# A change to a kernel

A Trainium2 kernel in Tile for eight cores. Each change is traced through the code before it is run; then its result is given, and at the end why.

## The inputs

From the reference program:

~~~python
D_MODEL = 1024
BATCH = 1
SEQ = 512
DEPTH = 1
N_ATTN_HEADS = 8
HEAD_DIM = 64
ATTN_WIDTH = N_ATTN_HEADS * HEAD_DIM
MOBA_BLOCK = 256
MOBA_TOPK = 3
MOBA_Q_BLOCK = 64
N_SGU_GROUPS = 8
SGU_GROUP_DIM = 64
SGU_WIDTH = N_SGU_GROUPS * SGU_GROUP_DIM
SGU_CHUNK = 128
D_FF = 2816
CONV_WIDTH = 3
N_MOD = 6
EPS = 1e-6
IN_WIDTH = 3 * ATTN_WIDTH + 2 * SGU_WIDTH + 2 * D_MODEL
kernel_name = 'hybrid_moba_gmlp_convffn_adaln'
_drawn_inputs = setup_float32
def setup_float32(seed: int = 0) -> dict:
    key = jax.random.key(0)
    ks = jax.random.split(key, 18)
    def nrm(k, shape, scale):
        return jax.random.normal(k, shape, jnp.float32) * scale
    L = DEPTH
    return {
        'x': nrm(ks[0], (BATCH, SEQ, D_MODEL), 1.0),
        'c': nrm(ks[1], (BATCH, D_MODEL), 1.0),
        'w_mod': nrm(ks[2], (L, D_MODEL, N_MOD * D_MODEL), 0.5 * D_MODEL ** -0.5),
        'b_mod': nrm(ks[3], (L, N_MOD * D_MODEL), 0.02),
        'g_mix': 1.0 + nrm(ks[4], (L, D_MODEL), 0.05),
        'w_in': nrm(ks[5], (L, D_MODEL, IN_WIDTH), D_MODEL ** -0.5),
        'g_sgu': 1.0 + nrm(ks[6], (L, SGU_WIDTH), 0.05),
        'w_sgu_s': nrm(ks[7], (L, N_SGU_GROUPS, SGU_CHUNK, SGU_CHUNK), SGU_CHUNK ** -0.5),
        'b_sgu_s': 1.0 + nrm(ks[8], (L, N_SGU_GROUPS, SGU_CHUNK), 0.1),
        'w_attn_br': nrm(ks[9], (L, ATTN_WIDTH, D_MODEL), ATTN_WIDTH ** -0.5),
        'w_sgu_br': nrm(ks[10], (L, SGU_WIDTH, D_MODEL), SGU_WIDTH ** -0.5),
        'w_out': nrm(ks[11], (L, D_MODEL, D_MODEL), D_MODEL ** -0.5),
        'g_ffn': 1.0 + nrm(ks[12], (L, D_MODEL), 0.05),
        'w_up': nrm(ks[13], (L, D_MODEL, 2 * D_FF), D_MODEL ** -0.5),
        'w_conv': nrm(ks[14], (L, CONV_WIDTH, 2 * D_FF), CONV_WIDTH ** -0.5),
        'b_conv': nrm(ks[15], (L, 2 * D_FF), 0.02),
        'w_down': nrm(ks[16], (L, D_FF, D_MODEL), D_FF ** -0.5),
        'g_final': 1.0 + nrm(ks[17], (D_MODEL,), 0.05),
    }
def setup_float32(seed=0):
    import zlib
    import numpy as np
    out = dict(_drawn_inputs(seed))
    spreads = {}
    factors = {'b_mod': 2.904,
     'g_mix': 6.102,
     'g_sgu': 8.0,
     'b_sgu_s': 5.113,
     'g_ffn': 4.069,
     'b_conv': 8.0}
    for name, (base, spread) in spreads.items():
        noise = np.random.default_rng([zlib.crc32(name.encode()), seed]).standard_normal(out[name].shape)
        drawn = base * np.exp(spread * noise) if base else spread * noise
        out[name] = jnp.asarray(drawn.astype(out[name].dtype))
    for name, factor in factors.items():
        out[name] = (out[name] * factor).astype(out[name].dtype)
    return out
def setup_inputs():
    return {k: jnp.asarray(v).astype(jnp.bfloat16) for k, v in setup_float32(0).items()}
~~~

## The kernel

This version passes the check below. Lines that stand in the diff are not repeated here, as marked.

~~~python
import concourse.bass as bass
from concourse.libnrt import PhysicalAddress, get_dma_mask_from_physical, logical_to_physical_core_id
from concourse import mybir
BF = mybir.dt.bfloat16
F32 = mybir.dt.float32
ACT = mybir.ActivationFunctionType
ALU = mybir.AluOpType
AX = mybir.AxisListType
SEQ8 = ("core_a", "core_b", "hbm")
EPS = 1e-6
NEG = -1e30
SYNC = mybir.DependencyInfo(mybir.DependencyClass.Sync, mybir.DependencyReason.DATA)
BLK = [(0, 128), (128, 128), (256, 96)]
def input_shard_spec():
    return {
        "x": (None, SEQ8, None),
# ... lines 17 to 22 stand in the diff
    }
def kernel(tc, ins, outs):
    nc = tc.nc
    V, S, G, T, P = nc.vector, nc.scalar, nc.gpsimd, nc.tensor, nc.sync
    x, c, w_mod, b_mod, g_mix = ins["x"], ins["c"], ins["w_mod"], ins["b_mod"], ins["g_mix"]
    w_in, g_sgu, w_sgu, b_sgu = ins["w_in"], ins["g_sgu"], ins["w_sgu_s"], ins["b_sgu_s"]
    w_ab, w_sb, w_out, g_ffn = ins["w_attn_br"], ins["w_sgu_br"], ins["w_out"], ins["g_ffn"]
    w_up, w_conv, b_conv, w_down, g_fin = ins["w_up"], ins["w_conv"], ins["b_conv"], ins["w_down"], ins["g_final"]
    out = outs[0]
# ... lines 32 to 42 stand in the diff
        tc.add_manual_dep(load.ins, inst.ins.name, SYNC, reason="keep the DMA queues free for the exchange")
        return load
    c_sb = sb([128, 1], BF, "c_sb")
    x_sb = sb([64, 1024], BF, "x_sb")
    wmod = sb([128, 6144], BF, "wmod")
    vec_sb = sb([48, 128], BF, "vec_sb")
    gmx_sb = sb([8, 128], BF, "gmx_sb")
    gff_sb = sb([8, 128], BF, "gff_sb")
    win = sb([128, 8, 576], BF, "win")
    P.dma_start(out=x_sb[:], in_=x[0, :, :])
    S.dma_start(out=c_sb[:], in_=c[0, :].rearrange("(p o) -> p o", o=1))
    S.preload_act_table(ACT.Abs_reciprocal_sqrt)
    P.dma_start(out=wmod[:, 0:2048], in_=w_mod[0, :, 0:2048])
    S.dma_start(out=vec_sb[:], in_=b_mod[0, :].rearrange("(j p) -> j p", p=128))
    pid = nc.sync.partition_id()
    def load_win(dst, col, n):
        return P.dma_start(out=win[:, :, dst:dst + n],
                           in_=w_in[0, :, bass.ds(pid * n + col, n)].rearrange("(c p) n -> p c n", p=128))
    load_win(0, 0, 64)
    load_win(64, 512, 64)
    P.dma_start(out=gmx_sb[:], in_=g_mix[0, :].rearrange("(j p) -> j p", p=128))
    idf = sb([128, 128], F32, "idf")
    idb = sb([128, 128], BF, "idb")
    ones = sb([128, 128], BF, "ones")
# ... lines 67 to 72 stand in the diff
    vaug = sb([128, 4, 65], BF, "vaug")
    m16 = sb([128, 16], F32, "m16")
    esel = sb([128, 2, 32], BF, "esel")
    pair = sb([128, 128], F32, "pair")
    G.memset(idf[:], 0.0)
    G.affine_select(out=idf[:], in_=idf[:], compare_op=ALU.not_equal, fill=1.0, base=0, pattern=[[-1, 128]], channel_multiplier=1)
    V.memset(zer[:], 0.0)
    V.memset(ones[:], 1.0)
    V.memset(mhalf[:], -0.5)
    V.memset(epsT[:], EPS)
    G.memset(mskN[:], 0.0)
# ... lines 84 to 89 stand in the diff
            T.matmul(pwm[:], lhsT=zer[:, 0:128], rhs=zer[:], start=True, stop=True, skip_group_check=True)
    modA_s = sb([128, 16], F32, "modA_s"); modA_d = sb([128, 8, 16], F32, "modA_d")
    modM_s = sb([128, 8], F32, "modM_s"); modM_d = sb([128, 8, 8], F32, "modM_d")
    modF_s = sb([128, 16], F32, "modF_s"); modF_d = sb([128, 8, 16], F32, "modF_d")
    modG_s = sb([1, 1024], BF, "modG_s"); modG_d = sb([8, 1024], BF, "modG_d")
# ... lines 95 to 102 stand in the diff
    y_d = [sb([128, 1024], BF, f"y_d{i}") for i in range(4)]
    o_s = [sb([128, 256], BF, f"o_s{i}") for i in range(2)]
    o_d = [sb([128, 8, 256], BF, f"o_d{i}") for i in range(2)]
# ... lines 106 to 113 stand in the diff
        inc = cc.remote_dma_broadcast_einops(d, s, remote_sem=sem, repeat=pat)
        cc.wait_inc(sem, inc, acquire=[d])
    def a2a(d, s, pat="R p (S s) -> S p R s"):
        sem = cc.sems[nsem[0]]; nsem[0] += 1
        inc = cc.remote_dma_broadcast_einops(d, s, remote_sem=sem, rearrange=pat)
        cc.wait_inc(sem, inc, acquire=[d])
    sqx = sb([64, 1024], BF, "sqx"); ssx = sb([64, 2], F32, "ssx"); rsx = sb([64, 1], F32, "rsx")
    tnh = sb([128, 1], F32, "tnh"); chalf = sb([128, 1], F32, "chalf"); cact = sb([128, 1], BF, "cact")
    warm(9)
    V.tensor_scalar(chalf[:], c_sb[:], 0.5, None, ALU.mult)
    V.scalar_tensor_tensor(sqx[:, 512:1024], x_sb[:, 512:1024], 1.0 / 1024, x_sb[:, 512:1024], ALU.mult, ALU.mult, accum_out=ssx[:, 1:2])
    S.activation(sqx[:, 0:512], x_sb[:, 0:512], ACT.Square, scale=1.0 / 32, accum_out=ssx[:, 0:1])
    ssq = sb([64, 1], F32, "ssq")
    V.tensor_tensor(ssq[:], ssx[:, 0:1], ssx[:, 1:2], ALU.add)
    V.tensor_copy(idb[:], idf[:])
    S.activation(rsx[:], ssq[:], ACT.Abs_reciprocal_sqrt, bias=epsT[0:64])
# ... lines 130 to 137 stand in the diff
        return pm
    vec = sb([128, 56], F32, "vec")
    b8 = sb([128, 48], F32, "b8")
    vt = ps(BF)
    T.transpose(vt[:, 0:48], vec_sb[:], idb[0:48, 0:48])
    pt = [ps(BF) for _ in range(2)]
    for h in range(2):
        V.tensor_scalar(xn[:, 512 * h:512 * h + 512], x_sb[:, 512 * h:512 * h + 512], rsx[:], None, ALU.mult)
        for k in range(4):
            kk = 4 * h + k
            T.transpose(pt[h][:, k * 64:k * 64 + 64], xn[:, kk * 128:kk * 128 + 128], idb[0:64, 0:64])
    warm(2)
    V.tensor_copy(xn_s[0][:], pt[0][:, 0:256])
    last_xn = V.tensor_copy(xn_s[1][:], pt[1][:, 0:256])
    V.scalar_tensor_tensor(cact[:], tnh[:], 1.0, chalf[:], ALU.add, ALU.mult)
    V.tensor_copy(vec[:, 0:48], vt[:, 0:48])
    V.tensor_scalar(b8[:], vec[:, 0:48], 0.125, None, ALU.mult)
    pmA = mod_mm(0, 16)
    last_modA = V.tensor_tensor(modA_s[:], pmA[:, 0:16], b8[:, 0:16], ALU.add)
    gather(xn_d[0][:], xn_s[0][:])
    gather(modA_d[:], modA_s[:])
# ... lines 159 to 174 stand in the diff
    P.dma_start(out=wsg[:], in_=w_sgu[0, 0, :, :])
    P.dma_start(out=bsg[:], in_=b_sgu[0, 0, :].rearrange("(p o) -> p o", o=1))
# ... lines 177 to 188 stand in the diff
    pg1 = ps(BF)
    T.transpose(pg1[:, 0:8], gmx_sb[:], idb[0:8, 0:8])
    V.tensor_copy(vec[:, 48:56], pg1[:, 0:8])
    xT = sb([128, 8, 64], F32, "xT")
    S.activation(xT[:].rearrange("p a b -> p (a b)"), pt2[:, 0:512], ACT.Copy)
    V.memset(qT[64:128, :], 0.0)
    V.memset(kT[64:128, :], 0.0)
    V.memset(vaug[:], 1.0)
    V.tensor_reduce(mA[:], modA_d[:].rearrange("p r f -> p f r"), AX.X, ALU.add)
    A1 = sb([128, 8], F32, "A1")
    V.scalar_tensor_tensor(A1[:], mA[:, 8:16], 1.0, vec[:, 48:56], ALU.add, ALU.mult)
    hT = sb([128, 8, 512], BF, "hT")
    for k in range(8):
        xnv = xn_d[k // 4][:].rearrange("p r (c s) -> p c r s", c=4)[:, k % 4]
        hk = hT[:, k].rearrange("p (r s) -> p r s", r=8)
        if k in (2, 5):
            S.activation(hk, xnv, ACT.Identity, scale=A1[:, k:k + 1], bias=mA[:, k:k + 1])
# ... lines 206 to 212 stand in the diff
    S.activation(qT[0:64, :], pq[0:64, :], ACT.Copy, scale=0.125)
    V.tensor_copy(kT[0:64, :], pk[64:128, :])
    def nat(p, t, w, c0, n, st):
        for k in range(8):
            T.matmul(p[:, w:w + n], lhsT=hT[:, k, t * 128:t * 128 + 128], rhs=win[:, k, c0:c0 + n],
                     start=(k == 0 and st), stop=(k == 7), skip_group_check=True)
    gvu = sb([128, 4, 128], F32, "gvu")
# ... lines 220 to 313 stand in the diff
    V.tensor_reduce(pair[:, 0:32], idf[:].rearrange("p (r i) -> p i r", i=32), AX.X, ALU.add)
    for u in range(2):
# ... lines 316 to 378 stand in the diff
    for h, hs in enumerate(halves):
# ... lines 380 to 398 stand in the diff
    for h in range(2):
        T.matmul(pgb[h][:], lhsT=ones[0:8, :], rhs=modG_d[:, 512 * h:512 * h + 512], start=True, stop=True)
    warm(5)
    rs2 = sb([128, 64], F32, "rs2")
    S.activation(rs2[:], pss[:, 0:64], ACT.Abs_reciprocal_sqrt, scale=1.0 / 1024, bias=epsT[:])
    S.preload_act_table(ACT.Silu)
    h2t = sb([128, 8, 64], F32, "h2t")
    for qd in range(4):
        hs = slice(2 * qd, 2 * qd + 2)
        if qd % 2 == 0:
            V.tensor_tensor(x2A[:, halves[qd // 2]], x2[:, halves[qd // 2]], bc4(A2, halves[qd // 2]), ALU.mult)
        V.tensor_tensor(h2t[:, hs], x2A[:, hs], rs2[:].unsqueeze(1).broadcast_to([128, 2, 64]), ALU.mult)
        last_h2 = V.tensor_tensor(h2_s[qd][:].rearrange("p (c s) -> p c s", c=2), h2t[:, hs],
                                  bc4(mF, hs), ALU.add)
        gather(h2_d[qd][:], h2_s[qd][:])
    gate(P.dma_start(out=wdn[:, 0:2], in_=w_down[0, 0:256, :].rearrange("(b p) n -> p b n", p=128)), last_h2)
# ... lines 415 to 422 stand in the diff
        n = BLK[b][1]
        V.tensor_tensor(wdg[0:n, b], wdn[0:n, b], gbc[0:n], ALU.mult)
    hv = [h2_d[h][:].rearrange("p r (c s) -> p c r s", c=2) for h in range(4)]
    ff = [sb([128, 512], BF, f"ff{b}") for b in range(3)]
    ta = [[sb([128, 512], F32, f"t{b}{g}") for g in range(2)] for b in range(2)]
    sl = [sb([128, 512], F32, f"sl{b}") for b in range(2)]
    def up(pu, b, g, ks):
        o, n = BLK[b]
        for k in ks:
            T.matmul(pu[0:n], lhsT=wup[:, k, 352 * g + o:352 * g + o + n], rhs=hv[k // 2][:, k % 2], start=(k == 0), stop=(k == 7))
    def conv(pu, b, g):
        o, n = BLK[b]
        tt = ta[b % 2][g]
        w = lambda i: cvT[0:n, b, 4 * g + i:4 * g + i + 1]
        S.activation(tt[0:n], pu[0:n], ACT.Identity, scale=w(2), bias=w(3))
        V.scalar_tensor_tensor(tt[0:n, 1:], pu[0:n, 0:511], w(1), tt[0:n, 1:], ALU.mult, ALU.add)
        V.scalar_tensor_tensor(tt[0:n, 2:], pu[0:n, 0:510], w(0), tt[0:n, 2:], ALU.mult, ALU.add)
    def glu(b):
        n = BLK[b][1]
        S.activation(sl[b % 2][0:n], ta[b % 2][0][0:n], ACT.Silu)
        rows = lambda a: a.rearrange("p (r t i) -> p r t i", t=4, i=16)
        (V if b == 2 else G).tensor_tensor(ff[b][0:n].rearrange("p (t r i) -> p r t i", t=4, i=16), rows(sl[b % 2][0:n]), rows(ta[b % 2][1][0:n]), ALU.mult)
    for b in range(3):
        pus = [ps() for _ in range(2)]
        if b == 0:
            for qd in range(4):
                for g in range(2):
                    up(pus[g], b, g, (2 * qd, 2 * qd + 1))
        for g in range(2):
            if b:
                up(pus[g], b, g, range(8))
            conv(pus[g], b, g)
            if g == 1 - b // 2:
                fold_gate(b)
        glu(b)
    S.preload_act_table(ACT.Abs_reciprocal_sqrt)
    def down(py, t, h, bs):
        for b in bs:
            n = BLK[b][1]
            T.matmul(py[:], lhsT=ff[b][0:n, 128 * t:128 * t + 128],
                     rhs=wdg[0:n, b, 512 * h:512 * h + 512], start=(b == 0), stop=(b == 2))
    order = [(t, h) for t in range(4) for h in range(2)]
    pys = {}
    for t, h in order[0:6]:
        pys[t, h] = ps()
        down(pys[t, h], t, h, (0, 1))
    pF = []
    def residual(a):
        pF.append(ps())
        for cb in range(8):
            hp = 32 * (cb // 2)
            T.matmul(pF[a][hp:hp + 32, (cb % 2) * 128:(cb % 2) * 128 + 128], lhsT=x2[:, cb, 32 * a:32 * a + 32], rhs=idf[:],
                     start=(cb % 2 == 0), stop=False, skip_group_check=True)
    residual(0)
    for t, h in order:
        if (t, h) not in pys:
            pys[t, h] = ps()
            down(pys[t, h], t, h, (0, 1))
        down(pys[t, h], t, h, (2,))
        dst = y_s[t][:, 512 * h:512 * h + 512]
        if h:
            V.tensor_copy(dst, pys[t, h][:])
        else:
            S.activation(dst, pys[t, h][:], ACT.Copy)
        if h:
            a2a(y_d[t][:], y_s[t][:], "R (S i) f -> S (R i) f")
    rs3 = [sb([128, 1], F32, f"rs3{a}") for a in range(2)]
    ss3 = [sb([128, 1], F32, f"ss3{a}") for a in range(2)]
    sq3 = sb([128, 256], BF, "sq3")
    residual(1)
    for a in range(2):
        for u in range(2):
            for q in range(4):
                T.matmul(pF[a][32 * q:32 * q + 32, 0:256], lhsT=esel[:, u], rhs=y_d[2 * a + u][:, 256 * q:256 * q + 256],
                         start=False, stop=(u == 1), skip_group_check=True)
        S.activation(sq3[:], pF[a][:, 0:256], ACT.Square, accum_out=ss3[a][:])
        pz = ps()
        T.matmul(pz[:, 0:1], lhsT=pair[:], rhs=ss3[a][:], start=True, stop=True)
        S.activation(rs3[a][:], pz[:, 0:1], ACT.Abs_reciprocal_sqrt, scale=1.0 / 1024, bias=epsT[:])
        V.scalar_tensor_tensor(o_s[a][:], pF[a][:, 0:256], rs3[a][:], gfb[:], ALU.mult, ALU.mult)
    def route(arm, a, b):
        base = arm.logical - arm.logical % 8
        src, dst = (logical_to_physical_core_id(base + q, arm.node_id_4) for q in (a, b))
        mask = get_dma_mask_from_physical(src, dst)
        return PhysicalAddress.from_phys(dst, node_id=arm.node_id_4), mask, bin(mask).count("1")
    osem = cc.sems[nsem[0]:nsem[0] + 2]
    for arm in tc.SwitchCoreId([E.Pool], n=128):
        r = arm.logical % 8
        to, mask, _ = route(arm, r, 0)
        for j in range(2):
            cc.remote_dma(o_d[j][:, r], o_s[j][:], remote_sem=osem[j], pid=to.pnc, routing_id=to.rid, dma_engine_mask=mask)
        if r == 0:
            total = sum(route(arm, q, 0)[2] for q in range(8))
            for j in range(2):
                cc.wait_inc(osem[j], total, acquire=[o_d[j][:]])
    ov = out[0].rearrange("(r a s) (q n) -> a q s r n", r=8, a=2, q=4)
    for a in range(2):
        for q in range(4):
            (P if q % 2 else S).dma_start(out=ov[a, q], in_=o_d[a][32 * q:32 * q + 32])
    es.close()
~~~

## The check

Each version is built for the chip and then run in the instruction-level simulator with its race detector on. The run must end, and the outputs must be finite and agree with the reference within bounds. A version can fail by a data race, a semaphore race, a deadlock, NaN or inf, wrong values, a read of memory that it has not written, or a refusal by the build. The simulator fills memory that was never written with NaN and refuses most reads of bytes that still belong to an earlier tile. Tile gives a tile its slot at its first write; tiles of one tag take their slots in the order in which the code first writes them, while other ready work may be reordered; a deadlock over slots is found when the kernel is built.

## Change 1, to the kernel above

~~~diff
--- before.py
+++ after.py
@@ -17,6 +17,9 @@
         "c": (None, SEQ8),
         "w_mod": (None, SEQ8, None),
         "w_down": (None, SEQ8, None),
+        "w_attn_br": (None, None, SEQ8),
+        "w_sgu_br": (None, None, SEQ8),
+        "w_out": (None, SEQ8, None),
         "g_sgu": (None, SEQ8),
         "w_sgu_s": (None, SEQ8, None, None),
         "b_sgu_s": (None, SEQ8, None),
@@ -32,11 +35,15 @@
     from contextlib import ExitStack
     es = ExitStack()
     cp = es.enter_context(tc.sbuf_pool(name="cp", bufs=1))
-    psp = es.enter_context(tc.psum_pool(name="psp", bufs=8))
+    psp = es.enter_context(tc.psum_pool(name="psp", bufs=1))
     def sb(shape, dt, name):
         return cp.tile(shape, dt, name=name)
-    def ps(dt=F32, name="mm"):
-        return psp.tile([128, 512 if dt == F32 else 1024], dt, name=name, tag="mm")
+    bank = [0]
+    order8 = (5, 6, 2, 4, 3, 0, 1, 7)
+    def ps(dt=F32, b=None):
+        if b is None:
+            b = order8[bank[0] % 8]; bank[0] += 1
+        return psp.tile([128, 512 if dt == F32 else 1024], dt, name=f"ps{b}", tag=f"b{b}")
     E = mybir.EngineType
     es.enter_context(tc.manual_schedule(engines={E.PE, E.Activation, E.DVE, E.SP, E.Pool}))
     def gate(load, inst):
@@ -67,6 +74,7 @@
     zer = sb([128, 512], BF, "zer")
     mskN = sb([128, 128], BF, "mskN")
     mskT = sb([128, 128], BF, "mskT")
+    tri = sb([128, 128], BF, "tri")
     mhalf = sb([128, 4], F32, "mhalf")
     epsT = sb([128, 1], F32, "epsT")
     qT = sb([128, 512], BF, "qT"); kT = sb([128, 512], BF, "kT")
@@ -84,6 +92,8 @@
     G.affine_select(out=mskN[:], in_=mskN[:], compare_op=ALU.is_ge, fill=NEG, base=0, pattern=[[-1, 128]], channel_multiplier=1)
     G.memset(mskT[:], 0.0)
     G.affine_select(out=mskT[:], in_=mskT[:], compare_op=ALU.is_ge, fill=NEG, base=0, pattern=[[1, 128]], channel_multiplier=-1)
+    G.memset(tri[:], 1.0)
+    G.affine_select(out=tri[:], in_=tri[:], compare_op=ALU.is_ge, fill=0.0, base=0, pattern=[[1, 128]], channel_multiplier=-1)
     def warm(n):
         pwm = ps()
         for _ in range(n):
@@ -95,8 +105,11 @@
     xn_s = [sb([128, 256], BF, f"xn_s{i}") for i in range(2)]
     xn_d = [sb([128, 8, 256], BF, f"xn_d{i}") for i in range(2)]
     ss_s = sb([128, 4], F32, "ss_s"); ss_d = sb([128, 8, 4], F32, "ss_d")
-    gt_s = sb([128, 2, 512], BF, "gt_s"); gt_d = sb([128, 8, 2, 64], BF, "gt_d")
-    at_s = sb([128, 512], BF, "at_s"); at_d = sb([128, 8, 64], BF, "at_d")
+    gt_s = sb([128, 2, 512], BF, "gt_s")
+    at_s = [sb([128, 256], BF, f"at_s{i}") for i in range(2)]
+    at_d = [sb([128, 8, 256], BF, f"at_d{i}") for i in range(2)]
+    z_s = [sb([128, 1024], BF, f"z_s{i}") for i in range(4)]
+    z_d = [sb([128, 1024], BF, f"z_d{i}") for i in range(4)]
     h2_s = [sb([128, 128], BF, f"h2_s{i}") for i in range(4)]
     h2_d = [sb([128, 8, 128], BF, f"h2_d{i}") for i in range(4)]
     y_s = [sb([128, 1024], BF, f"y_s{i}") for i in range(4)]
@@ -106,8 +119,8 @@
     for t in o_d:
         V.memset(t[:], 0.0)
     cc = es.enter_context(tc.collective(
-        replica_groups=[list(range(8))], sems=19,
-        shared_outs=[t[:] for t in (modA_d, modM_d, modF_d, modG_d, *xn_d, ss_d, gt_d, at_d, *h2_d, *y_d, *o_d)]))
+        replica_groups=[list(range(8))], sems=23,
+        shared_outs=[t[:] for t in (modA_d, modM_d, modF_d, modG_d, *xn_d, ss_d, *at_d, *z_d, *h2_d, *y_d, *o_d)]))
     nsem = [0]
     def gather(d, s, pat="R p f -> S p R f"):
         sem = cc.sems[nsem[0]]; nsem[0] += 1
@@ -130,8 +143,8 @@
     S.preload_act_table(ACT.Gelu_apprx_tanh)
     S.activation(tnh[:], c_sb[:], ACT.Tanh, scale=0.5)
     xn = sb([64, 1024], BF, "xn")
-    def mod_mm(j0, n):
-        pm = ps()
+    def mod_mm(j0, n, pm=None):
+        pm = pm or ps()
         for j in range(n):
             T.matmul(pm[:, j:j + 1], lhsT=wmod[:, (j0 + j) * 128:(j0 + j + 1) * 128], rhs=cact[:],
                      start=(j == 0), stop=True, skip_group_check=True)
@@ -159,16 +172,14 @@
     gather(xn_d[1][:], xn_s[1][:])
     mA = sb([128, 16], F32, "mA")
     mM = sb([128, 8], F32, "mM"); mF = sb([128, 16], F32, "mF")
-    wbr = sb([128, 8, 1024], BF, "wbr")
-    wo = sb([128, 8, 1024], BF, "wo")
-    def load_wbr(i, q):
-        p0, w = ((0, w_ab), (64, w_sb))[i]
-        return P.dma_start(out=wbr[p0:p0 + 64, :, 512 * q:512 * q + 512],
-                           in_=w[0, :, 512 * q:512 * q + 512].rearrange("(r p) n -> p r n", p=64))
+    wbr = sb([128, 8, 128], BF, "wbr")
+    wo = sb([128, 1024], BF, "wo")
+    cv = sb([8, 352], BF, "cv")
     gate(load_win(128, 2048, 64), last_modA)
     load_win(192, 1536, 64)
     load_win(256, 1024, 64)
-    load_win(320, 2560, 256)
+    load_win(320, 2560, 128)
+    load_win(448, 3584, 128)
     wsg = sb([128, 128], BF, "wsg")
     bsg = sb([128, 1], BF, "bsg")
     gsg = sb([128, 64], BF, "gsg")
@@ -177,12 +188,15 @@
     P.dma_start(out=gsg[:], in_=g_sgu[0:1, :].broadcast_to([128, 64]))
     P.dma_start(out=gff_sb[:], in_=g_ffn[0, :].rearrange("(j p) -> j p", p=128))
     load_mod = lambda j0, n: P.dma_start(out=wmod[:, 128 * j0:128 * (j0 + n)], in_=w_mod[0, :, 128 * j0:128 * (j0 + n)])
+    for h in range(2):
+        P.dma_start(out=cv[4 * h:4 * h + 3, :], in_=w_conv[0, :, bass.ds(pid * 352 + 2816 * h, 352)])
+        P.dma_start(out=cv[4 * h + 3:4 * h + 4, :], in_=b_conv[0:1, bass.ds(pid * 352 + 2816 * h, 352)])
+    for i, w in enumerate((w_ab, w_sb)):
+        P.dma_start(out=wbr[64 * i:64 * i + 64], in_=w[0, :, :].rearrange("(r p) n -> p r n", p=64))
+    P.dma_start(out=wo[:], in_=w_out[0, :, :])
     load_mod(16, 8)
-    load_wbr(0, 0)
-    load_mod(40, 8)
     bgf = sb([1, 1024], BF, "bgf")
     eighth = sb([1, 1], BF, "eighth")
-    P.dma_start(out=bgf[:], in_=b_mod[0:1, 5120:6144])
     pt2 = ps(BF)
     for k in range(8):
         T.transpose(pt2[:, k * 64:k * 64 + 64], x_sb[:, k * 128:k * 128 + 128], idb[0:64, 0:64])
@@ -206,7 +220,7 @@
         else:
             V.tensor_scalar(hk, xnv, A1[:, k:k + 1], mA[:, k:k + 1], ALU.mult, ALU.add)
     warm(7)
-    pq = ps(); pk = ps()
+    pq = ps(b=0); pk = ps(b=1)
     for i, k in enumerate((0, 1, 2, 3, 4, 6, 5, 7)):
         T.matmul(pq[0:64, :], lhsT=win[:, k, 0:64], rhs=hT[:, k], start=(i == 0), stop=(i == 7))
         T.matmul(pk[64:128, :], lhsT=win[:, k, 64:128], rhs=hT[:, k], start=(i == 0), stop=(i == 7))
@@ -220,94 +234,118 @@
     sqv = sb([128, 4, 64], F32, "sqv")
     negm = sb([128, 4], F32, "negm")
     dg = sb([128, 512], BF, "dg")
-    pv = [ps() for _ in range(2)]
-    for t in range(2):
-        nat(pv[0], t, t * 128, 128, 128, t == 0)
-    pS = {}
-    for i in (3, 2, 1, 0):
-        pS[i] = ps()
-        n = (i + 1) * 128
-        T.matmul(pS[i][:, 0:n], lhsT=qT[:, i * 128:n], rhs=kT[:, 0:n], start=True, stop=False, skip_group_check=True)
-        T.matmul(pS[i][:, i * 128:n], lhsT=idb[:], rhs=mskN[:], start=False, stop=True, skip_group_check=True)
-    for t in range(2, 4):
-        nat(pv[1], t, (t - 2) * 128, 128, 128, t == 2)
-    for i in (3, 2, 1, 0):
-        V.tensor_reduce(negm[:, i:i + 1], pS[i][:, 0:(i + 1) * 128], AX.X, ALU.max, negate=True)
-    S.activation(gvu[:, 0:2], pv[0][:, 0:256].rearrange("p (t n) -> p t n", t=2), ACT.Gelu_apprx_tanh)
-    for i in (3, 2):
-        S.activation(dg[:, i * 128:i * 128 + 128], idb[:], ACT.Copy, scale=negm[:, i:i + 1])
-    S.activation(gvu[:, 2:4], pv[1][:, 0:256].rearrange("p (t n) -> p t n", t=2), ACT.Gelu_apprx_tanh)
-    S.preload_act_table(ACT.Exp)
-    for i in (1, 0):
-        V.tensor_scalar(dg[:, i * 128:i * 128 + 128], idb[:], negm[:, i:i + 1], None, ALU.mult)
-    for t in range(4):
-        last_ss = V.scalar_tensor_tensor(sqv[:, t], gvu[:, t, 0:64], 1.0, gvu[:, t, 0:64], ALU.mult, ALU.mult, accum_out=ss_s[:, t:t + 1])
-    gather(ss_d[:], ss_s[:])
     wsgT = sb([128, 128], BF, "wsgT")
     gff = sb([128, 8], F32, "gff")
-    pw = ps(BF)
+    cvT = sb([128, 3, 8], F32, "cvT")
+    PT = [sb([128, 384], BF, "PT0"), sb([128, 4, 256], BF, "PT1")]
+    ssr = sb([128, 4], F32, "ssr"); rsv = sb([128, 4], F32, "rsv")
+    vsn = sb([128, 4, 64], BF, "vsn")
+    comb = sb([128, 4, 128], BF, "comb")
+    rec = sb([128, 4, 1], F32, "rec")
+    def score(i, b):
+        p = ps(b=b)
+        n = (i + 1) * 128
+        T.matmul(p[:, 0:n], lhsT=qT[:, i * 128:n], rhs=kT[:, 0:n], start=True, stop=False, skip_group_check=True)
+        T.matmul(p[:, i * 128:n], lhsT=idb[:], rhs=mskN[:], start=False, stop=True, skip_group_check=True)
+        return p
+    def row_max(i, p):
+        V.tensor_reduce(negm[:, i:i + 1], p[:, 0:(i + 1) * 128], AX.X, ALU.max, negate=True)
+    def diag(i):
+        V.tensor_scalar(dg[:, i * 128:i * 128 + 128], idb[:], negm[:, i:i + 1], None, ALU.mult)
+    def square(t):
+        return V.scalar_tensor_tensor(sqv[:, t], gvu[:, t, 0:64], 1.0, gvu[:, t, 0:64], ALU.mult, ALU.mult, accum_out=ss_s[:, t:t + 1])
+    def score_T(p, o, kt, c0, first):
+        c0 = max(c0, kt * 128)
+        n = (256 if c0 < 256 else 512) - c0
+        T.matmul(p[:, o:o + n], lhsT=kT[:, kt * 128:kt * 128 + 128], rhs=qT[:, c0:c0 + n], start=first, stop=False, skip_group_check=True)
+        T.matmul(p[:, o:o + n], lhsT=ones[:], rhs=dg[:, c0:c0 + n], start=False, stop=kt * 128 < c0, skip_group_check=True)
+        if c0 == kt * 128:
+            T.matmul(p[:, o:o + 128], lhsT=idb[:], rhs=mskT[:], start=False, stop=True, skip_group_check=True)
+    pv = [ps(b=2), ps(b=5)]
+    pS = {}
+    for u in range(2):
+        for t in range(2):
+            nat(pv[u], 2 * u + t, t * 128, 128, 128, t == 0)
+        for i, b in (((1, 3), (0, 4)), ((3, 6), (2, 7)))[u]:
+            pS[i] = score(i, b)
+    for u in range(2):
+        S.activation(gvu[:, 2 * u:2 * u + 2], pv[u][:, 0:256].rearrange("p (t n) -> p t n", t=2), ACT.Gelu_apprx_tanh)
+    S.preload_act_table(ACT.Exp)
+    row_max(1, pS[1]); row_max(0, pS[0])
+    diag(1); diag(0)
+    for t in range(4):
+        last_ss = square(t)
+    gather(ss_d[:], ss_s[:])
+    row_max(3, pS[3]); row_max(2, pS[2])
+    diag(3); diag(2)
+    pT0 = ps(b=3)
+    score_T(pT0, 0, 0, 0, True)
+    score_T(pT0, 256, 1, 0, False)
+    S.activation(PT[0][:], pT0[:, 0:384], ACT.Exp)
+    pvv = ps(b=0)
+    for t in range(4):
+        nat(pvv, t, t * 64, 256, 64, t == 0)
+    V.tensor_copy(vaug[:, :, 0:64], pvv[:, 0:256].rearrange("p (t n) -> p t n", t=4))
+    pw = ps(BF, b=1)
     T.transpose(pw[:, 0:128], wsg[:], idb[:])
     T.transpose(pw[:, 128:136], gff_sb[:], idb[0:8, 0:8])
-    V.tensor_copy(wsgT[:], pw[:, 0:128])
-    V.tensor_copy(gff[:], pw[:, 128:136])
-    pg = [ps() for _ in range(2)]
+    for b, (o, n) in enumerate(BLK):
+        T.transpose(pw[0:n, 136 + b * 8:144 + b * 8], cv[:, o:o + n], idb[0:8, 0:8])
+    V.tensor_tensor(wsgT[:], pw[:, 0:128], tri[:], ALU.mult)
+    pg = [ps(b=2), ps(b=4)]
     def gate_mm(g, ks):
         for k in ks:
             T.matmul(pg[g][:], lhsT=win[:, k, 320 + 128 * g:448 + 128 * g], rhs=hT[:, k], start=(k == 0), stop=(k == 7))
-    pmM = mod_mm(16, 8)
-    V.tensor_tensor(modM_s[:], pmM[:, 0:8], b8[:, 16:24], ALU.add)
-    gather(modM_d[:], modM_s[:])
-    G.affine_select(out=wsgT[:], in_=wsgT[:], compare_op=ALU.is_ge, fill=0.0, base=0, pattern=[[1, 128]], channel_multiplier=-1)
     gate_mm(0, range(0, 2))
-    PT = sb([128, 4, 512], BF, "PT")
-    for kt in (3, 2, 1, 0):
-        o = kt * 128
-        pT = ps()
-        T.matmul(pT[:, o:512], lhsT=kT[:, o:o + 128], rhs=qT[:, o:512], start=True, stop=False, skip_group_check=True)
-        T.matmul(pT[:, o:512], lhsT=ones[:], rhs=dg[:, o:512], start=False, stop=False, skip_group_check=True)
-        T.matmul(pT[:, o:o + 128], lhsT=idb[:], rhs=mskT[:], start=False, stop=True, skip_group_check=True)
-        S.activation(PT[:, kt, o:512], pT[:, o:512], ACT.Exp)
-    pvv = ps()
-    for t in range(4):
-        nat(pvv, t, t * 64, 256, 64, t == 0)
-    ssr = sb([128, 4], F32, "ssr"); rsv = sb([128, 4], F32, "rsv")
+    pT1 = [ps(b=5), ps(b=6)]
+    for kt in range(4):
+        score_T(pT1[kt // 2], 256 * (kt % 2), kt, 256, kt % 2 == 0)
+    S.activation(PT[1][:, 0:2].rearrange("p a b -> p (a b)"), pT1[0][:], ACT.Exp)
+    S.activation(PT[1][:, 2:4].rearrange("p a b -> p (a b)")[:, 0:384], pT1[1][:, 0:384], ACT.Exp)
     V.tensor_reduce(ssr[:], ss_d[:].rearrange("p r f -> p f r"), AX.X, ALU.add)
     V.tensor_scalar(ssr[:], ssr[:], 1.0 / 512, EPS, ALU.mult, ALU.add)
     G.tensor_tensor(rsv[:], ssr[:], mhalf[:], ALU.pow)
-    vsn = sb([128, 4, 64], BF, "vsn")
-    for t in range(4):
-        V.scalar_tensor_tensor(vsn[:, t], gvu[:, t, 0:64], rsv[:, t:t + 1], gsg[:], ALU.mult, ALU.mult)
-    S.activation(vaug[:, :, 0:64], pvv[:, 0:256].rearrange("p (t n) -> p t n", t=4), ACT.Copy)
-    gate_mm(0, range(2, 3))
-    gate(load_wbr(1, 0), last_ss)
-    load_wbr(0, 1)
-    load_wbr(1, 1)
-    comb = sb([128, 4, 128], BF, "comb")
-    po = ps()
-    for i in range(4):
-        for kt in range(i + 1):
-            T.matmul(po[:, i * 65:i * 65 + 65], lhsT=PT[:, kt, i * 128:i * 128 + 128], rhs=vaug[:, kt],
-                     start=(i == 0 and kt == 0), stop=(kt == i), skip_group_check=True)
-    pov = po[:, 0:260].rearrange("p (t n) -> p t n", t=4)
-    rec = sb([128, 4, 1], F32, "rec")
-    V.reciprocal(rec[:], pov[:, :, 64:65])
-    V.tensor_tensor(comb[:, :, 0:64], pov[:, :, 0:64], rec[:].broadcast_to([128, 4, 64]), ALU.mult)
-    gate_mm(0, range(3, 4))
-    pmx = ps()
-    T.matmul(pmx[:, 0:256], lhsT=wsgT[:], rhs=vsn[:].rearrange("p t n -> p (t n)"), start=True, stop=True)
-    gate_mm(0, range(4, 6))
-    last_cmb = V.scalar_tensor_tensor(comb[:, :, 64:128], pmx[:, 0:256].rearrange("p (t n) -> p t n", t=4), bsg[:], gvu[:, :, 64:128], ALU.add, ALU.mult)
-    psg = ps(BF)
-    for t in range(4):
-        last_tr = T.transpose(psg[:, t * 128:t * 128 + 128], comb[:, t], idb[:])
-    last_at = V.tensor_scalar(at_s[:], psg[:, 0:512], 0.5, None, ALU.mult)
-    a2a(at_d[:], at_s[:])
-    gate_mm(0, range(6, 8))
-    S.activation(gt_s[:, 0], pg[0][:], ACT.Tanh, scale=0.5)
-    gate_mm(1, range(8))
-    last_gt = S.activation(gt_s[:, 1], pg[1][:], ACT.Tanh, scale=0.5)
+    def keysT(i, kt):
+        if i < 2:
+            o = 256 * kt + 128 * (i - kt)
+            return PT[0][:, o:o + 128]
+        o = 128 * (i - max(kt, 2))
+        return PT[1][:, kt, o:o + 128]
+    gates = {0: [[(0, 2, 4)], [(0, 4, 6)]], 1: [[(0, 6, 8)], [(1, 0, 3)]]}
+    for u in range(2):
+        ts = slice(2 * u, 2 * u + 2)
+        for g, a, b in gates[u][0]:
+            gate_mm(g, range(a, b))
+        po = ps(b=(7, 1)[u])
+        for j in range(2):
+            i = 2 * u + j
+            for kt in range(i + 1):
+                T.matmul(po[:, j * 65:j * 65 + 65], lhsT=keysT(i, kt), rhs=vaug[:, kt],
+                         start=(j == 0 and kt == 0), stop=(kt == i), skip_group_check=True)
+        pov = po[:, 0:130].rearrange("p (t n) -> p t n", t=2)
+        V.reciprocal(rec[:, ts], pov[:, :, 64:65])
+        V.tensor_tensor(comb[:, ts, 0:64], pov[:, :, 0:64], rec[:, ts].broadcast_to([128, 2, 64]), ALU.mult)
+        for t in range(2 * u, 2 * u + 2):
+            V.scalar_tensor_tensor(vsn[:, t], gvu[:, t, 0:64], rsv[:, t:t + 1], gsg[:], ALU.mult, ALU.mult)
+        for g, a, b in gates[u][1]:
+            gate_mm(g, range(a, b))
+        pmx = ps(b=(3, 5)[u])
+        T.matmul(pmx[:, 0:128], lhsT=wsgT[:], rhs=vsn[:, ts].rearrange("p t n -> p (t n)"), start=True, stop=True)
+        V.scalar_tensor_tensor(comb[:, ts, 64:128], pmx[:, 0:128].rearrange("p (t n) -> p t n", t=2), bsg[:], gvu[:, ts, 64:128], ALU.add, ALU.mult)
+        psg = ps(BF, b=(0, 6)[u])
+        for j in range(2):
+            T.transpose(psg[:, j * 128:j * 128 + 128], comb[:, 2 * u + j], idb[:])
+        last_at = V.tensor_scalar(at_s[u][:], psg[:, 0:256], 0.5, None, ALU.mult)
+        gather(at_d[u][:], at_s[u][:])
+        if u == 0:
+            S.activation(gt_s[:, 0], pg[0][:], ACT.Tanh, scale=0.5)
+    gate_mm(1, range(3, 8))
+    S.activation(gt_s[:, 1], pg[1][:], ACT.Tanh, scale=0.5)
     S.preload_act_table(ACT.Abs_reciprocal_sqrt)
-    a2a(gt_d[:], gt_s[:], "R p g (S s) -> S p R g s")
+    pmM = ps(b=7)
+    pmM = mod_mm(16, 8, pmM)
+    V.tensor_tensor(modM_s[:], pmM[:, 0:8], b8[:, 16:24], ALU.add)
+    gather(modM_d[:], modM_s[:])
     V.memset(esel[:], 0.0)
     V.memset(eighth[:], 0.125)
     V.tensor_reduce(m16[:], idb[:].rearrange("p (r i) -> p i r", i=16), AX.X, ALU.add)
@@ -316,63 +354,67 @@
         V.tensor_copy(esel[:, u, 16 * u:16 * u + 16], m16[:])
     for u in range(1, 4):
         V.tensor_copy(pair[:, 32 * u:32 * u + 32], pair[:, 0:32])
+    V.tensor_copy(gff[:], pw[:, 128:136])
+    V.tensor_copy(cvT[:, 0:2].rearrange("p b f -> p (b f)"), pw[:, 136:152])
+    V.tensor_copy(cvT[0:96, 2], pw[0:96, 152:160])
     wup = sb([128, 8, 704], BF, "wup")
     wdn = sb([128, 3, 1024], BF, "wdn")
-    cv = sb([8, 352], BF, "cv")
     gfb = sb([128, 256], BF, "gfb")
-    def load_wo(q):
-        return P.dma_start(out=wo[:, 2 * q:2 * q + 2], in_=w_out[0, 256 * q:256 * q + 256, :].rearrange("(r p) n -> p r n", p=128))
     def load_wup(kh, h):
         return P.dma_start(out=wup[:, 4 * kh:4 * kh + 4, 352 * h:352 * h + 352],
                            in_=w_up[0, 512 * kh:512 * kh + 512, bass.ds(pid * 352 + 2816 * h, 352)].rearrange("(c p) n -> p c n", p=128))
-    gate(load_wo(0), last_tr)
-    load_wo(1)
-    gate(load_wo(2), last_gt)
-    load_wo(3)
-    load_mod(24, 16)
+    gate(load_mod(24, 16), last_at)
+    load_mod(40, 8)
+    P.dma_start(out=bgf[:], in_=b_mod[0:1, 5120:6144])
     load_wup(0, 0)
-    load_wup(0, 1)
-    for h in range(2):
-        P.dma_start(out=cv[4 * h:4 * h + 3, :], in_=w_conv[0, :, bass.ds(pid * 352 + 2816 * h, 352)])
-        P.dma_start(out=cv[4 * h + 3:4 * h + 4, :], in_=b_conv[0:1, bass.ds(pid * 352 + 2816 * h, 352)])
-    mT = sb([128, 8, 64], BF, "mT")
-    m1 = sb([128, 8, 64], BF, "m1")
-    m2 = sb([128, 8, 64], BF, "m2")
-    pa = [ps() for _ in range(2)]
-    pb = [ps() for _ in range(2)]
-    ga = gt_d[:, 0:4].rearrange("p r g s -> p (r g) s")
-    gs = gt_d[:, 4:8].rearrange("p r g s -> p (r g) s")
-    for h in range(2):
-        for cb in range(4):
-            col = (4 * h + cb) * 128
-            for r in range(8):
-                st = (cb == 0 and r == 0)
-                T.matmul(pa[h][:, cb * 64:cb * 64 + 64], lhsT=wbr[0:64, r, col:col + 128], rhs=at_d[0:64, r], start=st, stop=(r == 7), skip_group_check=True)
-                T.matmul(pb[h][:, cb * 64:cb * 64 + 64], lhsT=wbr[64:128, r, col:col + 128], rhs=at_d[64:128, r], start=st, stop=(r == 7), skip_group_check=True)
-        hs = slice(4 * h, 4 * h + 4)
-        V.scalar_tensor_tensor(m1[:, hs], ga[:, hs], 1.0, pa[h][:, 0:256].rearrange("p (c s) -> p c s", c=4), ALU.add, ALU.mult)
-        V.scalar_tensor_tensor(m2[:, hs], gs[:, hs], 1.0, pb[h][:, 0:256].rearrange("p (c s) -> p c s", c=4), ALU.add, ALU.mult)
-        V.tensor_tensor(mT[:, hs], m1[:, hs], m2[:, hs], ALU.add)
+    mT = sb([128, 512], BF, "mT")
+    m1 = [sb([128, 256], BF, f"m1{u}") for u in range(2)]
+    m2 = [sb([128, 256], BF, f"m2{u}") for u in range(2)]
+    for u in range(2):
+        pa = ps(b=(3, 1)[u]); pb = ps(b=(0, 7)[u])
+        for r in range(8):
+            T.matmul(pa[:, 0:256], lhsT=wbr[0:64, r], rhs=at_d[u][0:64, r], start=(r == 0), stop=(r == 7))
+            T.matmul(pb[:, 0:256], lhsT=wbr[64:128, r], rhs=at_d[u][64:128, r], start=(r == 0), stop=(r == 7))
+        cs = slice(256 * u, 256 * u + 256)
+        V.scalar_tensor_tensor(m1[u][:], gt_s[:, 0, cs], 1.0, pa[:, 0:256], ALU.add, ALU.mult)
+        V.scalar_tensor_tensor(m2[u][:], gt_s[:, 1, cs], 1.0, pb[:, 0:256], ALU.add, ALU.mult)
+        rows = lambda a: a[:].rearrange("p (r t i) -> p r t i", t=4, i=16)
+        V.tensor_tensor(mT[:].rearrange("p (t r i) -> p r t i", t=4, i=16)[:, 4 * u:4 * u + 4], rows(m1[u]), rows(m2[u]), ALU.add)
     V.tensor_reduce(mM[:], modM_d[:].rearrange("p r f -> p f r"), AX.X, ALU.add)
+    for t in range(4):
+        for h in range(2):
+            pz = ps()
+            T.matmul(pz[:], lhsT=mT[:, 128 * t:128 * t + 128], rhs=wo[:, 512 * h:512 * h + 512], start=True, stop=True)
+            dst = z_s[t][:, 512 * h:512 * h + 512]
+            if h:
+                last_z = V.tensor_copy(dst, pz[:])
+            else:
+                S.activation(dst, pz[:], ACT.Copy)
+        a2a(z_d[t][:], z_s[t][:], "R (S i) f -> S (R i) f")
+    gate(load_wup(0, 1), last_z)
+    load_wup(1, 0)
+    load_wup(1, 1)
+    pmF = mod_mm(24, 16)
+    V.tensor_tensor(modF_s[:], pmF[:, 0:16], b8[:, 24:40], ALU.add)
+    gather(modF_d[:], modF_s[:])
     pgr = [ps() for _ in range(2)]
     for h in range(2):
         T.matmul(pgr[h][0:1, :], lhsT=cact[:], rhs=wmod[:, 5120 + 512 * h:5632 + 512 * h], start=True, stop=False)
         T.matmul(pgr[h][0:1, :], lhsT=eighth[:], rhs=bgf[:, 512 * h:512 * h + 512], start=False, stop=True)
         S.activation(modG_s[:, 512 * h:512 * h + 512], pgr[h][0:1, :], ACT.Copy)
     gather(modG_d[:], modG_s[:], "R p f -> S (R p) f")
+    A2 = sb([128, 8], F32, "A2")
+    V.tensor_reduce(mF[:], modF_d[:].rearrange("p r f -> p f r"), AX.X, ALU.add)
+    V.scalar_tensor_tensor(A2[:], mF[:, 8:16], 1.0, gff[:], ALU.add, ALU.mult)
+    pw2 = [ps() for _ in range(2)]
+    for t in range(4):
+        for cb in range(8):
+            T.matmul(pw2[cb // 4][:, (cb % 4) * 64 + 16 * t:(cb % 4) * 64 + 16 * t + 16], lhsT=z_d[t][:, cb * 128:cb * 128 + 128],
+                     rhs=esel[:, 0, 0:16], start=(t == 0 and cb % 4 == 0), stop=(t == 3), skip_group_check=True)
     x2 = sb([128, 8, 64], F32, "x2")
     xg = sb([128, 8, 64], F32, "xg")
     sq2 = sb([128, 8, 64], BF, "sq2")
     x2A = sb([128, 8, 64], F32, "x2A")
-    pw2 = [ps() for _ in range(2)]
-    for kh in range(2):
-        for h in range(2):
-            for cb in range(4):
-                col = (4 * h + cb) * 128
-                for k in range(4 * kh, 4 * kh + 4):
-                    T.matmul(pw2[h][:, cb * 64:cb * 64 + 64], lhsT=wo[:, k, col:col + 128], rhs=mT[:, k],
-                             start=(cb == 0 and k == 0), stop=(k == 7), skip_group_check=True)
-    pmF = mod_mm(24, 16)
     pss = ps()
     halves = [slice(0, 4), slice(4, 8)]
     bc4 = lambda v, hs: v[:, hs].unsqueeze(2).broadcast_to([128, hs.stop - hs.start, 64])
@@ -380,19 +422,9 @@
         V.tensor_tensor(xg[:, hs], pw2[h][:, 0:256].rearrange("p (c s) -> p c s", c=4), bc4(mM, hs), ALU.mult)
         V.tensor_tensor(x2[:, hs], xg[:, hs], xT[:, hs], ALU.add)
         S.activation(sq2[:, hs], x2[:, hs], ACT.Square)
-    last_F = V.tensor_tensor(modF_s[:], pmF[:, 0:16], b8[:, 24:40], ALU.add)
-    gather(modF_d[:], modF_s[:])
-    gate(load_wup(1, 0), last_F)
-    load_wup(1, 1)
     for b in range(8):
         T.matmul(pss[:, 0:64], lhsT=ones[:], rhs=sq2[:, b], start=(b == 0), stop=(b == 7))
     A2 = sb([128, 8], F32, "A2")
-    V.tensor_reduce(mF[:], modF_d[:].rearrange("p r f -> p f r"), AX.X, ALU.add)
-    V.scalar_tensor_tensor(A2[:], mF[:, 8:16], 1.0, gff[:], ALU.add, ALU.mult)
-    cvT = sb([128, 3, 8], F32, "cvT")
-    pc = ps(BF)
-    for b, (o, n) in enumerate(BLK):
-        T.transpose(pc[0:n, b * 8:b * 8 + 8], cv[:, o:o + n], idb[0:8, 0:8])
     gbc = sb([128, 1024], BF, "gbc")
     wdg = sb([128, 3, 1024], BF, "wdg")
     pgb = [ps() for _ in range(2)]
@@ -415,8 +447,6 @@
     P.dma_start(out=wdn[0:96, 2], in_=w_down[0, 256:352, :])
     for q in range(4):
         P.dma_start(out=gfb[32 * q:32 * q + 32, :], in_=g_fin[256 * q:256 * q + 256].rearrange("(o n) -> o n", o=1).broadcast_to([32, 256]))
-    S.activation(cvT[:, 0:2].rearrange("p b f -> p (b f)"), pc[:, 0:16], ACT.Copy)
-    S.activation(cvT[0:96, 2], pc[0:96, 16:24], ACT.Copy)
     for h in range(2):
         S.activation(gbc[:, 512 * h:512 * h + 512], pgb[h][:], ACT.Copy)
     def fold_gate(b):
~~~

### Trace

1. Hunks in order.
   - Shards: `w_attn_br`, `w_sgu_br` split by column; `w_out` by row.
   - PSUM: one tag with `bufs=8` becomes eight tags `b0`..`b7` with `bufs=1`; unnumbered calls walk `order8`.
   - `tri` mask added. `gt_d` gone; `at_s`/`at_d` halved and doubled in number; `z_s`/`z_d` added; 23 semaphores.
   - `mod_mm` takes a tile; `wbr`, `wo` shrink; `cv` loads move up.
   - Attention rewritten with fixed banks. `pw` (bank 1) now also holds the `cvT` transposes beside that of `gff`, with their copies placed later.
   - Output projection is now partial products plus `a2a`; `modF` and `A2` work moves up; the old `A2` write is removed.

2. Semaphores. Calls: xn 2, modA 1, ss 1, at 2, modM 1, z 4, modF 1, modG 1, h2 4, y 4 make 21, plus `osem` 2 = 23. That equals `sems=23`, and each index is taken once.

3. Shapes. `wbr` is [128, 8, 128]: a [512, 128] shard viewed as `"(r p) n -> p r n"` with p=64 gives [64, 8, 128], which matches `wbr[64 * i:64 * i + 64]`. The `w_out` shard [128, 1024] fits `wo`. `win` columns 320..448 and 448..576 match `gate_mm` slices `320 + 128 * g`.

4. Does `PT` indexing agree with `score_T`? For `PT[0]`, kt=0 covers queries 0..255 at offset 0, and kt=1 covers 128..255 at 256. `keysT(1, 1)` gives o=256, `keysT(1, 0)` gives 128. For `PT[1]`, kt=3 starts at c0=384 and lands at offset 256+0 of its bank, so `keysT(3, 3)` with o=0 is right; kt=2 with i=3 gives o=128. The last exp writes 384 columns, exactly those produced. Indexing holds.

5. Is `score_T` accumulation sound in a shared bank? Only the first group in each bank has `first=True`; the other starts false on different columns. The Trainium skill's PSUM page says that bits cleared by the first matmul make a later group's first write overwrite. kt=1's columns 256..383 are untouched before that, so this closes.

6. Causal masking of `wsgT` moved from a Pool select to `V.tensor_tensor(wsgT[:], pw[:, 0:128], tri[:], ALU.mult)`. It has one PSUM input and one SBUF input, and `tri` is written by `G.memset` and `affine_select` earlier. It is legal.

7. Banks before the loop. Scores 1, 0, 3, 2 sit in banks 3, 4, 6, 7. `pT0` reuses 3 after `row_max(1, ...)`; `pg` uses 2 and 4 after the gelu and `row_max(0, ...)`; `pT1` uses 5 and 6 after the second gelu and `row_max(3, ...)`; `pvv` uses 0 after `pq`. Every earlier reader precedes the next writer's dependants, so these close.

8. Bank 1 next. `pk = ps(b=1)` is read by the `kT` copy; then `pw = ps(BF, b=1)` is filled by the transposes. Who reads `pw`? First the `wsgT` multiply, before the loop. Then, after the loop and after the `esel`/`pair` work, `V.tensor_copy(gff[:], pw[:, 128:136])` and the two `cvT` copies. So `pw` keeps bank 1's only slot until those three copies are done.

9. Who wants bank 1 meanwhile? `po = ps(b=(7, 1)[u])`. Trip u=0 takes bank 7, whose earlier holder `pS[2]` ended with `row_max(2, ...)`. Trip u=1 takes bank 1, so its first matmul into `po` (i=2, kt=0) needs `pw` released, which needs the `gff` and `cvT` copies on VectorE.

10. Can VectorE reach those copies? In trip u=1 it has first `V.reciprocal(rec[:, ts], pov[:, :, 64:65])`, which reads that very `po`, and later the `comb`, `at_s` and `modM_s` operations. The context is `tc.manual_schedule(engines={E.PE, E.Activation, E.DVE, E.SP, E.Pool})`, which names DVE. With DVE kept in written order, `reciprocal` waits for `po`, `po` waits for `pw`'s slot, and the slot waits for copies queued behind `reciprocal`. That is a closed cycle. With one slot under `b1`, no other bank can serve. If ready DVE work could still be hoisted, the copies could run early and the cycle would open; the listed engines speak against that.

11. The remaining fixed banks: `pmx` 3 and 5, `psg` 0 and 6, `pmM` 7, `pa`/`pb` 3, 0, 1, 7. Their earlier holders are read before each reuse, apart from bank 1's `pw`.

12. `A2`. The moved block makes `A2 = sb([128, 8], F32, "A2")` and writes it. After the `pss` loop the unchanged line `A2 = sb([128, 8], F32, "A2")` still stands and rebinds the name, while the instruction that filled it is removed. `bc4(A2, halves[qd // 2])` then reads the second tile, which no printed line writes. That is a read of an unwritten tile, or of the earlier tile's bytes, on any schedule.

13. Output projection: `z_s[t]` rows are 128 tokens in order (r i), 16 per core. `a2a` with `"R (S i) f -> S (R i) f"` gives `z_d` 8x16 rows, and `esel[:, 0, 0:16]` sums over r. `mT` is permuted to `(t r i)`, which agrees. The `pw2` starts per bank are at t=0, cb 0 and 4 only, so these sums hold.

14. Ranking. Two faults stand: the bank 1 slot cycle and the second, unwritten `A2`. The slot cycle appears while the build assigns slots, before it comes to the later `A2` read. Forecast: the build should stop at a deadlock over `b1`. If VectorE work were free to move ahead, the unwritten `A2` read would be the failure instead.

Verdict before the run: it deadlocks (chance of passing: 3 in 100).

### Result

The version deadlocked.

~~~text
concourse.bass_interp.DeadlockException: Deadlock detected!
Tile ps1_534 (needed by I-535, InstMatmult from kernel.py::323) is waiting for a slot of tag 'b1' of pool 'psp' (bufs=1); all of that tag's slots are held by ps1_482.
If the tiles on a line above must be live at the same time, raise bufs= for their tag or give some of them another tag.
Core 0, ins I-536, InstMatmult from kernel.py::323 deadlocked waiting for instruction I-535, InstMatmult from kernel.py::323 to start in instruction I-536
Core 0, ins I-537, InstMatmult from kernel.py::323 deadlocked waiting for instruction I-536, InstMatmult from kernel.py::323 to start in instruction I-537
Core 0, ins I-542, InstReciprocal from kernel.py::326 deadlocked waiting for instruction I-537, InstMatmult from kernels/tile_ow
~~~

## Trying a fix

Step 10 found it. I-535 on line 323 is trip u=1's first `po` matmul, needing `ps1_534`; `ps1_482` is `pw`, and I-542 on line 326 is the `reciprocal` ahead of its copies. The last line is cut. Step 12's second `A2` is mended too.

~~~diff
--- before.py
+++ after.py
@@ -293,4 +293,7 @@
         T.transpose(pw[0:n, 136 + b * 8:144 + b * 8], cv[:, o:o + n], idb[0:8, 0:8])
     V.tensor_tensor(wsgT[:], pw[:, 0:128], tri[:], ALU.mult)
+    V.tensor_copy(gff[:], pw[:, 128:136])
+    V.tensor_copy(cvT[:, 0:2].rearrange("p b f -> p (b f)"), pw[:, 136:152])
+    V.tensor_copy(cvT[0:96, 2], pw[0:96, 152:160])
     pg = [ps(b=2), ps(b=4)]
     def gate_mm(g, ks):
@@ -338,5 +341,5 @@
         last_at = V.tensor_scalar(at_s[u][:], psg[:, 0:256], 0.5, None, ALU.mult)
         gather(at_d[u][:], at_s[u][:])
-        if u == 0:
+        if u == 1:
             S.activation(gt_s[:, 0], pg[0][:], ACT.Tanh, scale=0.5)
     gate_mm(1, range(3, 8))
@@ -355,7 +358,4 @@
     for u in range(1, 4):
         V.tensor_copy(pair[:, 32 * u:32 * u + 32], pair[:, 0:32])
-    V.tensor_copy(gff[:], pw[:, 128:136])
-    V.tensor_copy(cvT[:, 0:2].rearrange("p b f -> p (b f)"), pw[:, 136:152])
-    V.tensor_copy(cvT[0:96, 2], pw[0:96, 152:160])
     wup = sb([128, 8, 704], BF, "wup")
     wdn = sb([128, 3, 1024], BF, "wdn")
@@ -425,5 +425,4 @@
     for b in range(8):
         T.matmul(pss[:, 0:64], lhsT=ones[:], rhs=sq2[:, b], start=(b == 0), stop=(b == 7))
-    A2 = sb([128, 8], F32, "A2")
     gbc = sb([128, 1024], BF, "gbc")
     wdg = sb([128, 3, 1024], BF, "wdg")
~~~

The three `pw` copies now precede the loop, so bank 1 is free before `po` needs it. `A2` keeps its written tile. A further hidden fault is mended: in trip u=0 the tanh read `pg[0]` after only k=0..5, since k=6, 7 come in trip u=1; it now follows them. The copies wait only on transposes that TensorE already runs first. The main remaining risk is a value or race fault in the new projection path. Chance of passing: 77 in 100.

The patched version passed the check.

The run confirms the three mends (four hunks) together, not the tanh move or the `A2` deletion alone; the patched version was not run on a chip. The patch cures the fault. In the code, the first tanh now stands after trip u=1's `gather`. Listing k=6 and k=7 under trip u=0 in `gates` would be another place to mend that read.

## Why change 1 failed

A tag with `bufs=1` gives its slot to the next tile only after the last reader of the tile that holds it, so that reader must not stand, on an engine kept in written order, behind work that needs the next tile. The message gives the one slot. Before the change all PSUM tiles shared tag `mm` with `bufs=8`, so one late reader did not block the next tile.

On a chip. The build stops while the instructions are being ordered, so no program exists and nothing reaches a chip.

The trace in hindsight. The forecast was right, by the right cause. Steps 8 to 10 decided it. The doubt left in step 10, whether DVE work could be hoisted, is settled by the deadlock.

Two steps are false. Step 1 says that `at_s`/`at_d` are "halved and doubled in number". That holds for `at_s` only: `at_d` goes from one [128, 8, 64] tile to two of [128, 8, 256], so each is four times as large. Step 14 says "Two faults stand", but there is a third that no step names. `gates` puts `(0, 6, 8)` in trip u=1, while the failing version writes `S.activation(gt_s[:, 0], pg[0][:], ACT.Tanh, scale=0.5)` at the end of trip u=0. That activation reads `pg[0]` before the products of k=6 and k=7 are added, so what it reads is only a partial sum. The patched version runs it at the end of trip u=1, after those matmuls; this has no part in the deadlock.

Step 12's second fault stands in the code: the rebound `A2` has no writer. Neither fault was run by itself, since the build stopped first and the patched version mends both.

To carry over. When a pool goes from many shared slots to one slot per tag, list for each tile its last reader and check that this reader does not stand, on its in-order engine, behind work that needs the tag's next tile.
